# A change to a kernel

A Trainium2 kernel in raw Bass. Each change is traced through the code before it is run; then its result is given, and at the end why.

## The inputs

From the reference program:

~~~python
D_MODEL = 1024
BATCH = 1
SEQ = 512
DEPTH = 2
N_MIXERS = 2
RMS_EPS = 1e-6
LN_EPS = 1e-5
CHUNK = 128
A_WIDTH = 2 * D_MODEL
A_GROUPS = 8
A_GROUP_DIM = A_WIDTH // A_GROUPS
B_WIDTH = 3 * D_MODEL // 2
B_HEADS = 12
B_HEAD_DIM = B_WIDTH // B_HEADS
CONV_WIDTH = 4
RG_C = 8.0
N_A_LAYERS = (DEPTH + 1) // 2
N_B_LAYERS = DEPTH // 2
DEPTH_2 = 1
N_MEM = 256
EPS = 1e-6
FOX_HEADS = 8
FOX_HEAD_DIM = 64
FOX_WIDTH = FOX_HEADS * FOX_HEAD_DIM
Q_BLOCK = 128
GDN_HEADS = 4
GDN_HEAD_DIM = 128
GDN_WIDTH = GDN_HEADS * GDN_HEAD_DIM
CHUNK_2 = 64
MIX_WIDTH = FOX_WIDTH + GDN_WIDTH
IN_PROJ_SIZES = (FOX_WIDTH, FOX_WIDTH, FOX_WIDTH, FOX_HEADS,
                 GDN_WIDTH, GDN_WIDTH, GDN_WIDTH, GDN_WIDTH, GDN_HEADS, GDN_HEADS)
IN_PROJ_WIDTH = sum(IN_PROJ_SIZES)
SPLIT_POINTS = tuple(np.cumsum(IN_PROJ_SIZES)[:-1].tolist())
MEM_HEADS = 4
MEM_HEAD_DIM = D_MODEL // MEM_HEADS
D_FF = 2816
FFN_RESIDUAL_WEIGHT = 0.5
_drawn_inputs = setup_inputs
def setup_inputs(seed=0):
    out = dict(first_inputs(seed))
    for name, value in second_inputs(seed + 1).items():
        if name != "x":
            out[name + "_2"] = value
    return out
def setup_inputs(seed=0):
    import zlib
    import numpy as np
    out = dict(_drawn_inputs(seed))
    spreads = {}
    factors = {'a_ln_w': 3.056,
     'a_ln_b': 7.842,
     'b_gate_a_b': 8.0,
     'b_gate_x_b': 8.0,
     'ffn1_pre_norm_2': 3.209,
     'ffn1_post_norm_2': 4.552,
     'gdn_out_norm_2': 5.106,
     'mix_post_norm_2': 4.205,
     'mem_pre_norm_2': 4.91,
     'mem_kv_norm_2': 3.409,
     'mem_post_norm_2': 17.773,
     'ffn2_pre_norm_2': 87.209,
     'ffn2_post_norm_2': 158.943}
    for name, (base, spread) in spreads.items():
        noise = np.random.default_rng([zlib.crc32(name.encode()), seed]).standard_normal(out[name].shape)
        drawn = base * np.exp(spread * noise) if base else spread * noise
        out[name] = __import__('jax').numpy.asarray(drawn.astype(out[name].dtype))
    for name, factor in factors.items():
        out[name] = (out[name] * factor).astype(out[name].dtype)
    return out
~~~

## The kernel

This version passes the check below. Parts that the changes do not touch are left out, as marked.

~~~python
from contextlib import ExitStack
import numpy as np
import concourse.bass as bass
from concourse import mybir
F32 = mybir.dt.float32
F32R = mybir.dt.float32r
I32 = mybir.dt.int32
ALU = mybir.AluOpType
ACT = mybir.ActivationFunctionType
AX = mybir.AxisListType
P = 128
SEQ = 512
# ... lines 13 to 22 left out
FOXH, FOXD = 8, 64
GH, GD = 4, 128
CH = 64
# ... lines 26 to 32 left out
SLOT = (0, 6, 12, 17)
RMAX = 22
# ... lines 35 to 45 left out
    _at += _n
NVEC = _at
class Phase:
    def __init__(self, name, rounds, tiles):
        self.name, self.rounds, self.tiles = name, rounds, tiles
        self.units = UNITS[tiles]
        self.base = 0
    def used(self, r, j):
        return 4 * (self.base + r) + j + 1
PHASES = [
    Phase("a_v", 8, 16), Phase("a_ug", 16, 16), Phase("a_out", 8, 16),
    Phase("b_in", 12, 16), Phase("b_out", 8, 12),
    Phase("ffn1_up", 22, 16), Phase("ffn1_down", 8, 22),
    Phase("mem_k", 4, 16), Phase("fox_v", 2, 16), Phase("small", 2, 4), Phase("fox_qk", 4, 16),
    Phase("gdn_qkv", 6, 16), Phase("gdn_z", 2, 16), Phase("mix_out", 4, 16), Phase("mem_v", 4, 16), Phase("mem_q", 4, 16), Phase("mem_o", 4, 16),
    Phase("ffn2_up", 22, 16), Phase("ffn2_down", 8, 22),
]
PH = {ph.name: ph for ph in PHASES}
def number(phases):
    base = 0
    for ph in phases:
# ... lines 67 to 79 stand in the diff
                body(pair * 2 + parity, parity, pair)
# ... lines 81 to 86 stand in the diff
        eng.sem_inc(passed, 1)
def _members(kind, *parts):
    return [(f"{name}_{kind}", n) for name, n in parts]
STATS = ("s0", 1), ("s1", 1), ("s2", 1), ("s2b", 1), ("m", 1), ("f1", 1), ("s3", 1), ("mx", 1), ("s4", 1), ("mo", 1), ("s5", 1), ("f2", 1)
SPLITS = ("s0", KD), ("s1", KD), ("s2", KD), ("m", KD), ("s3", KD), ("m2", KD), ("s4", KD), ("s5", KD)
SQUARES = ("s0", KD), ("s1", KD), ("s2", 2 * KD), ("m", KD), ("s3", KD), ("s4", KD), ("s5", KD)
BRANCHES = ("f1", KD), ("mx", KD), ("mo", KD), ("f2", KD)
FFNS = ("a", KA), ("ffn1", KF), ("ffn2", KF)
SHARED = [
    _members("sum", *(s for s in STATS if s[0] != "s2b")), _members("diag", *STATS), _members("rows", *STATS), _members("rb", *STATS),
    _members("hi", *SPLITS), _members("lo", *SPLITS), _members("sq", *SQUARES), _members("added", *SQUARES),
    *(_members(kind, *BRANCHES) for kind in ("f", "sq", "added")),
    _members("x", ("f1", KD), ("mx", KD), ("mo", KD - 3), ("f2", KD - 3)),
    *(_members(kind, *FFNS) for kind in ("tg", "tu", "y", "yh", "yl")),
    _members("sg", *FFNS[1:]), _members("neg", ("lam", 1), ("rows", 1)), _members("exp", ("lam", 1), ("rows", 1)),
    *(_members(kind, ("gl", 2 * GH), ("go", GH)) for kind in ("sq", "sums", "diags", "spread", "scaled")),
    *([(f"b_{b}", n * KB), (f"g_{g}", n * 3 * GH)] for b, g, n in (("xb", "xb", 1), ("xc0", "c0", 1), ("taps", "taps", 2), ("xc", "conv", 1))),
    *(_members(kind, ("fx", FOXH * TOK), ("ma", MH * TOK)) for kind in ("s", "nm", "e", "p", "t", "pt")),
    [("causal", 2), ("masks", 28)], [("b_thg", KB), ("g_th", 4 * GH)], [("b_sg", KB), ("fx_r", FOXH * TOK)],
    [("raw_first0", 16), ("mem_in", 32)], [("raw_first1", 16), ("stored", 16 * KD)],
# ... lines 107 to 121 left out
    def due(self, name, value):
        return self(name), value + self.start.get(name, 0)
class Chain:
    def __init__(self, eng, sem):
        self.eng, self.sem, self.at, self.n = eng, sem, 0, 0
    def __call__(self, instruction):
        instruction.then_inc(self.sem, 1)
        self.at = self.at + 1
        self.n += 1
        self.eng.wait_ge(self.sem, self.at)
def first(r):
    return isinstance(r, int) and r == 0
def build(nc, dram, out, phases=PHASES, dump=None):
# ... lines 135 to 137 left out
    with ctx:
        base = 16640
        def place(name, at_kib, shape, dt=F32):
            return nc.alloc_sbuf_tensor_at(name, [P] + shape, dt, offset=base + int(at_kib * KIB))
# ... lines 142 to 146 left out
        RAW = place("raw_weights", 144, [2, RMAX, P])
        WH = place("weights_hi", 166, [RMAX, P], F32R)
# ... lines 149 to 157 left out
        def vec(name, k=0):
            return V_[:, bass.ds(VEC[name] + k, 1)] if not isinstance(k, int) else V_[:, VEC[name] + k:VEC[name] + k + 1]
        PS = [ctx.enter_context(nc.psum_tensor(f"bank{i}", [P, SEQ], F32))[:, :] for i in range(8)]
        S = Sems(nc, ctx)
        due = S.due
        units_ready, units_used = S("units_ready"), S("units_used")
        def wait(eng, sem, value):
            wait_alone(eng, sem, value, S("scalar_passed") if eng is nc.scalar else S("gpsimd_passed"))
# ... lines 166 to 177 left out
        B_XB = place("b_xb", YAT + 62, [2, SEQ + 8])
        B_XC = place("b_xc", YAT + 66.5, [2, SEQ])
        B_TG = place("b_tg", YAT + 70.5, [2, SEQ])
        B_TMP = place("b_temps", YAT + 74.5, [10, SEQ])
        Y_H = place("ffn_y_hi", YAT, [KF, SEQ], F32R)
        Y_L = place("ffn_y_lo", YAT + 44, [KF, SEQ], F32R)
        def sp_loads(sp):
            for ph in phases:
                src = dram[ph.name]
                def body(r, parity, pair, ph=ph, src=src):
                    if isinstance(r, int) and ph.base + r == 0:
                        at = 0
                        for j, n in enumerate(ph.units):
                            sp.dma_start(RAW[:, 0, at:at + n, :].rearrange("p t n -> p (t n)"), src[0][:, at * P:(at + n) * P]).then_inc(S(f"raw_first{j}"), 16)
                            at += n
                        return
                    if not (isinstance(r, int) and ph.base + r < 2):
                        sp.wait_ge(units_ready, 4 * (ph.base - 1) + 4 * r)
                    sp.dma_start(RAW[:, parity, 0:ph.tiles, :].rearrange("p t n -> p (t n)"), src[r]).then_inc(S(f"raw{parity}"), 16)
                rounds(sp, ph, body)
        def split_unit(pool, ph, r, j, parity):
# ... lines 199 to 209 stand in the diff
            for ph in phases:
                if ph.name == "gdn_qkv":
                    pool_fox(pool)
                if ph.name in ("gdn_qkv", "gdn_z"):
                    continue
                after_first = None
                if ph.name == "a_ug":
                    pool_causal_w_s(pool)
                elif ph.name == "fox_qk":
                    pool_causal_mask(pool)
                elif ph.name == "mix_out":
                    pool_fox_lo(pool)
                    pool_levels(pool)
                    pool_gates(pool)
                elif ph.name == "ffn2_up":
                    after_first = lambda: pool_residuals(pool, "mo", "mem_post", 1.0, F2)
                def body(r, parity, pair, ph=ph, after_first=after_first):
                    very_first = isinstance(r, int) and ph.base + r == 0
                    if not very_first:
                        loaded(pool, ph, parity, pair)
                    for j in range(4):
                        if very_first:
                            pool.wait_ge(*due(f"raw_first{j}", 16))
                        split_unit(pool, ph, r, j, parity)
                    if first(r) and after_first:
                        after_first()
                rounds(pool, ph, body)
        def feature_tile(pe, ph, r, js, ps, xh, xl, ready=None):
            k, last_k = 0, sum(ph.units[j] for j in js) - 1
            for j in js:
                pe.wait_ge(units_ready, ph.used(r, j))
                for t in range(ph.units[j]):
                    if ready:
                        ready(k)
                    wh, wl = WH[:, SLOT[j] + t, :], WL[:, SLOT[j] + t, :]
# ... lines 245 to 248 left out
                last.then_inc(units_used, 1)
        def tile_pair(pe, ph, banks, xh, xl, ready):
            for k in range(KD):
                ready(k)
                for i in range(2):
# ... lines 254 to 256 left out
                    wh, wl = WH[:, SLOT[j] + t, :], WL[:, SLOT[j] + t, :]
# ... lines 258 to 260 left out
                    if j == 0 and t == 3:
                        last.then_inc(units_used, 1)
            last.then_inc(units_used, 3)
        def token_tiles(pe, ph, r, parity, banks, xh, xl, ready=None, free=None):
            for j in range(4):
# ... lines 266 to 269 left out
                wh = WH[:, SLOT[j]:SLOT[j] + 4, :].rearrange("p t n -> p (t n)")
                wl = WL[:, SLOT[j]:SLOT[j] + 4, :].rearrange("p t n -> p (t n)")
# ... lines 272 to 278 left out
                last.then_inc(units_used, 1)
        def bank_free(pe, name, r):
            if not (isinstance(r, int) and r < 2):
# ... lines 282 to 300 left out
        def dve_column(dve, step, name, ps, col, width, eps, n=TOK):
# ... lines 302 to 305 left out
        def dve_diag(dve, step, name, col, diag, n=TOK):
# ... lines 307 to 310 left out
        def act_split(act, name, k, parity, src, gain, ready, sq_scales=(None,)):
            ready()
            n = len(sq_scales)
            nc.scalar.activation(XH[:, k, :], src, ACT.Copy, scale=gain).then_inc(S(f"{name}_hi"), 1)
            for q, sc in enumerate(sq_scales):
                if not (isinstance(k, int) and k < 2):
                    wait(act, *due(f"{name}_added", (k - 1) * n))
                kw = {} if sc is None else {"scale": sc}
                nc.scalar.activation(T[:, 2 * q + parity, :], src, ACT.Square, **kw).then_inc(S(f"{name}_sq"), 1)
        def dve_split(dve, name, k, parity, src, gain, accs):
# ... lines 321 to 323 left out
            for q, acc in enumerate(accs):
                dve.wait_ge(*due(f"{name}_sq", k * n + (q + 1)))
                sq = T[:, 2 * q + parity, :]
                if first(k):
# ... lines 328 to 332 left out
        def act_rows(act, name, ps, dst, n=SEQ):
            wait(act, *due(f"{name}_rows", 1))
            nc.scalar.activation(dst, ps[:, 0:n], ACT.Copy).then_inc(S(f"{name}_rb"), 1)
# ... lines 336 to 339 left out
        def act_setup(act):
# ... lines 341 to 346 left out
            wait(act, *due("vecs_in", 16))
            for k in range(KD):
                act_split(act, "s0", k, k % 2, A_X[:, k, :], vec("norm0", k), lambda: wait(act, *due(f"x_in{k // 2}", 16)))
# ... lines 350 to 358 left out
        def pool_setup(pool):
            nc.gpsimd.memset(IDENT[:, :], 0.0).then_inc(S("ident"), 1)
            pool.wait_ge(*due("ident", 1))
            nc.gpsimd.affine_select(out=IDENT[:, :], in_=IDENT[:, :], compare_op=ALU.not_equal, fill=1.0, base=0,
                                    pattern=[[-1, P]], channel_multiplier=1).then_inc(S("ident"), 1)
        def pool_causal_w_s(pool):
            pool.wait_ge(*due("ws_in", 16))
            nc.gpsimd.affine_select(out=A_WS[:, :, :], in_=A_WS[:, :, :], compare_op=ALU.is_ge, fill=0.0, base=0,
                                    pattern=[[0, AG], [1, P]], channel_multiplier=-1).then_inc(S("ws_causal"), 1)
        def pe_a_v(pe):
            def body(r, parity, pair):
                def ready(k):
                    if isinstance(r, int) and r < 2:
                        pe.wait_ge(*due("s0_lo", k + 1))
                def free(i):
                    if not isinstance(r, int):
                        pe.wait_ge(*due("a_v_free", pair * 4 + (i - 3)))
                token_tiles(pe, PV, r, parity, PS[0:4], XH, XL, ready, free)
                if first(r):
                    pe.wait_ge(*due("ones", 1))
                    pe_sum(pe, "s0", ACC, PS[7])
                elif isinstance(r, int):
                    pe_spread(pe, "s0", DIAG, PS[6])
            rounds(pe, PV, body)
        def act_a_v(act):
            def body(r, parity, pair):
                if parity:
                    if isinstance(r, int):
                        wait(act, *due("s0_diag", 1))
                    wait(act, units_used, PV.used(r, 3))
                    for i in range(TOK):
                        nc.scalar.activation(A_V[:, i, bass.ds(pair * SEQ, SEQ)], PS[i], ACT.Gelu_apprx_tanh, scale=COL[:, i:i + 1]).then_inc(S("a_v_free"), 1)
                    if isinstance(r, int):
                        act_rows(act, "s0", PS[6], RB[:, :])
# ... lines 393 to 395 left out
            def body(r, parity, pair):
                if parity:
                    for i in range(TOK):
                        dve.wait_ge(*due("a_v_free", pair * 4 + (i + 1)))
                        step(nc.vector.bn_stats(BN[:, i, pair, :], A_V[:, i, bass.ds(pair * SEQ, SEQ)]))
# ... lines 401 to 406 left out
        def pe_a_ug(pe):
# ... lines 408 to 412 left out
            def body(r, parity, pair):
                for i, read in enumerate(("a_tu", "a_tg")):
                    bank_free(pe, read, r)
                    feature_tile(pe, PU, r, (2 * i, 2 * i + 1), PS[2 * parity + i], XH, XL)
                pe.wait_ge(*due("a_vn", r + 1))
                if not (isinstance(r, int) and r < 2):
                    pe.wait_ge(*due("a_s_read", r - 1))
                elif first(r):
                    pe.wait_ge(*due("ws_sums_copied", 2))
                for n in range(TOK):
                    last = nc.tensor.matmul(PS[4 + parity][:, n * P:(n + 1) * P], A_VN[:, parity, n, :], A_WS[:, pair, :], start=True, stop=True)
                last.then_inc(S("a_spatial"), 1)
            rounds(pe, PU, body)
        def act_a_ug(act):
            for half in range(2):
                wait(act, *due("ws_sums", half + 1))
                nc.scalar.activation(A_RS[:, 4 * half:4 * half + 4, :].rearrange("p g t -> p (g t)"), PS[4 + half], ACT.Copy).then_inc(S("ws_sums_copied"), 1)
            def body(r, parity, pair):
                wait(act, *due("a_tu", r + 1))
                nc.scalar.activation(T[:, 3, :], T[:, 0, :], ACT.Gelu_apprx_tanh).then_inc(S("a_gu"), 1)
                wait(act, *due("a_tg", r + 1))
                nc.scalar.activation(T[:, 4, :], T[:, 1, :], ACT.Tanh, scale=0.5).then_inc(S("a_th"), 1)
                wait(act, *due("a_y", r + 1))
                nc.scalar.activation(A_YH[:, r, :], T[:, 5, :], ACT.Copy).then_inc(S("a_yh"), 1)
            rounds(act, PU, body)
        def dve_a_ug(dve, step):
# ... lines 439 to 441 left out
            def body(r, parity, pair):
                if not (isinstance(r, int) and r < 2):
# ... lines 444 to 447 left out
                dve.wait_ge(units_used, PU.used(r, 1))
                nc.vector.tensor_tensor(T[:, 0, :], PS[2 * parity], RB[:, :], ALU.mult).then_inc(S("a_tu"), 1)
                dve.wait_ge(units_used, PU.used(r, 3))
# ... lines 451 to 466 left out
        def pe_a_out(pe):
            pe.wait_ge(*due("a_tg", PU.rounds))
            def body(r, parity, pair):
                bank_free(pe, "a_x", r)
                feature_tile(pe, PO, r, range(4), PS[parity], A_YH, A_YL,
                             (lambda k: pe.wait_ge(*due("a_yl", k + 1))) if first(r) else None)
            rounds(pe, PO, body)
        def act_a_out(act):
            wait(act, *due("a_yl", KA))
            act.dma_start(X[:, :, :], dram["x"]).then_inc(S("x_again"), 16)
            rounds(act, PO, lambda r, parity, pair: act_split(
                act, "s1", r, parity, X[:, r, :], vec("norm1", r), lambda: wait(act, *due("a_x", r + 1))))
        def dve_a_out(dve, step):
            dve.wait_ge(*due("x_again", 16))
            def body(r, parity, pair):
                dve.wait_ge(units_used, PO.used(r, 3))
                nc.vector.tensor_tensor(X[:, r, :], PS[parity], X[:, r, :], ALU.add).then_inc(S("a_x"), 1)
                dve_split(dve, "s1", r, parity, X[:, r, :], vec("norm1", r), [ACC])
            rounds(dve, PO, body)
        PB, PBO = PH["b_in"], PH["b_out"]
# ... lines 487 to 502 left out
        def act_exp_neg(act, name, e):
            wait(act, *due(f"{name}_neg", 1))
# ... lines 505 to 518 left out
        def act_b_loads(act):
            wait(act, units_used, PO.used(PO.rounds - 1, 3))
            act.dma_start(B_GW[:, :, :, :].rearrange("p h g n -> p (h g n)"), dram["b_gates"]).then_inc(S("gates_in"), 16)
        XB0 = 8
        def pe_b_in(pe):
            def gates(r, parity):
                pe.wait_ge(*due("b_xc", r + 1))
                pe.wait_ge(*due("b_stage", r + 1))
                if not (isinstance(r, int) and r < 2):
# ... lines 528 to 530 left out
            def body(r, parity, pair):
                if first(r):
                    pe.wait_ge(*due("a_x", PO.rounds))
                    tile_pair(pe, PB, PS[0:2], XH, XL, lambda k: pe.wait_ge(*due("s1_lo", k + 1)))
                    pe_sum(pe, "s1", ACC, PS[7])
                    return
                bank_free(pe, "b_xb", r)
                feature_tile(pe, PB, r, (0, 1), PS[2 * parity], XH, XL)
                second = isinstance(r, int) and r == 1
                if second:
                    pe_spread(pe, "s1", DIAG, PS[6])
                else:
                    gates(r - 1, 1 - parity)
                bank_free(pe, "b_tg", r)
                feature_tile(pe, PB, r, (2, 3), PS[2 * parity + 1], XH, XL)
                if second:
                    gates(0, 0)
            rounds(pe, PB, body)
            gates(PB.rounds - 1, 1)
        TR_, TL_, A2_, TI_, SQ_, THG, Y_, BT_, H_ = (B_TMP[:, i, :] for i in (0, 2, 3, 4, 5, 6, 7, 8, 9))
        A_OF = (T[:, 0, :], T[:, 1, :])
        def act_b_in(act):
            def gate_activations(r, parity):
                wait(act, *due("b_gates", 2 * r + 1))
                if not first(r):
                    wait(act, *due("b_m2", r))
                nc.scalar.activation(TR_, PS[4 + 2 * parity], ACT.Tanh, scale=0.5, bias=HBA[:, bass.ds(r, 1)]).then_inc(S("b_thr"), 1)
                wait(act, *due("b_gates", 2 * r + 2))
                nc.scalar.activation(TI_, PS[5 + 2 * parity], ACT.Tanh, scale=0.5, bias=HBX[:, bass.ds(r, 1)]).then_inc(S("b_thi"), 1)
                wait(act, *due("b_thr", r + 1))
                if not (isinstance(r, int) and r < 2):
                    wait(act, *due("b_scan", r - 1))
                nc.scalar.activation(A_OF[parity], TR_, ACT.Exp, scale=N4[:, bass.ds(r, 1)], bias=N4[:, bass.ds(r, 1)]).then_inc(S("b_a"), 1)
                nc.scalar.activation(TL_, TR_, ACT.Tanh, scale=P4[:, bass.ds(r, 1)], bias=P4[:, bass.ds(r, 1)]).then_inc(S("b_tl"), 1)
                wait(act, *due("b_a", r + 1))
                nc.scalar.activation(A2_, A_OF[parity], ACT.Square).then_inc(S("b_a2"), 1)
            def round_y(r):
                wait(act, *due("b_y", r + 1))
                nc.scalar.activation(B_YH[:, r, :], Y_, ACT.Copy).then_inc(S("b_yh"), 1)
            def side_and_root(r, parity):
                wait(act, *due("b_tg", r + 1))
                if not first(r):
                    wait(act, *due("b_sg", r))
                nc.scalar.activation(THG, B_TG[:, parity, :], ACT.Tanh, scale=0.5).then_inc(S("b_thg"), 1)
                wait(act, *due("b_m2", r + 1))
                if not first(r):
                    wait(act, *due("b_scan", r))
                nc.scalar.activation(SQ_, A2_, ACT.Sqrt).then_inc(S("b_mult"), 1)
            def body(r, parity, pair):
                if first(r):
                    wait(act, *due("gates_in", 16))
                    act_rows(act, "s1", PS[6], RB[:, :])
                wait(act, *due("b_xb", r + 1))
                nc.scalar.activation(B_XC[:, parity, :], B_XB[:, parity, XB0:XB0 + SEQ], ACT.Identity,
                                     scale=V_[:, bass.ds(VEC["conv"] + 3 * KB + r, 1)], bias=V_[:, bass.ds(VEC["conv_b"] + r, 1)]).then_inc(S("b_xc0"), 1)
# ... lines 586 to 597 stand in the diff
            side_and_root(last, 1)
            round_y(last)
        def dve_b_in(dve, step):
            dve_column(dve, step, "s1", PS[7][:, 0:4], COL, D, RMS_EPS)
            dve_diag(dve, step, "s1", COL, DIAG)
            def side(r, parity):
                dve.wait_ge(units_used, PB.used(r, 3))
                nc.vector.tensor_tensor(B_TG[:, parity, :], PS[2 * parity + 1], RB[:, :], ALU.mult).then_inc(S("b_tg"), 1)
            def conv(r, parity):
                dve.wait_ge(*due("b_xc0", r + 1))
                for tap in range(3):
                    tapped = nc.vector.scalar_tensor_tensor(
                        out=B_XC[:, parity, :], in0=B_XB[:, parity, XB0 - 3 + tap:XB0 - 3 + tap + SEQ],
                        scalar=V_[:, bass.ds(VEC["conv"] + tap * KB + r, 1)], in1=B_XC[:, parity, :], op0=ALU.mult, op1=ALU.add)
                    if tap < 2:
                        tapped.then_inc(S("b_taps"), 1)
                        dve.wait_ge(*due("b_taps", 2 * r + (tap + 1)))
                tapped.then_inc(S("b_xc"), 1)
                dve.wait_ge(*due("b_xc", r + 1))
            def scan(r, parity):
                if not first(r):
# ... lines 619 to 636 left out
            def side_gate(r, parity):
                if not first(r):
# ... lines 639 to 641 left out
            def body(r, parity, pair):
                if first(r):
                    dve.wait_ge(*due("s1_rb", 1))
                dve.wait_ge(units_used, PB.used(r, 1))
                nc.vector.tensor_tensor(B_XB[:, parity, XB0:XB0 + SEQ], PS[2 * parity], RB[:, :], ALU.mult).then_inc(S("b_xb"), 1)
                second = isinstance(r, int) and r == 1
                if not first(r):
                    side(r - 1, 1 - parity)
                    if not second:
                        scan(r - 2, parity)
                conv(r, parity)
                if not first(r):
                    input_term(r - 1, 1 - parity)
                    if not second:
                        low_y(r - 2)
                    root_term(r - 1)
                    side_gate(r - 1, 1 - parity)
            nc.vector.memset(B_XB[:, :, 0:8], 0.0).then_inc(S("b_pad"), 1)
            rounds(dve, PB, body)
            last = PB.rounds - 1
# ... lines 662 to 669 left out
        def pe_b_out(pe):
            def products(bank, j, ts):
                for t in ts:
                    k = 3 * j + t
                    pe.wait_ge(*due("b_yl", k + 1))
                    wh, wl = WH[:, SLOT[j] + t, :], WL[:, SLOT[j] + t, :]
# ... lines 676 to 679 left out
            def body(r, parity, pair):
                if first(r):
                    pe.wait_ge(*due("b_tg", PB.rounds - 1))
                    for j in range(3):
                        pe.wait_ge(units_ready, PBO.used(0, j))
                        products(PS[0], j, range(3)).then_inc(units_used, 1)
                    pe.wait_ge(units_ready, PBO.used(0, 3))
                    products(PS[0], 3, range(2))
                elif isinstance(r, int) and r == 1:
                    for j in range(3):
                        pe.wait_ge(units_ready, PBO.used(1, j))
                        products(PS[1], j, range(3))
                    products(PS[0], 3, range(2, 3)).then_inc(units_used, 4)
                    pe.wait_ge(units_ready, PBO.used(1, 3))
                    products(PS[1], 3, range(3)).then_inc(units_used, 1)
                else:
                    bank_free(pe, "b_x", r)
                    feature_tile(pe, PBO, r, range(4), PS[parity], B_YH, B_YL)
            rounds(pe, PBO, body)
        def act_b_out(act):
            rounds(act, PBO, lambda r, parity, pair: act_split(
                act, "s2", r, parity, X[:, r, :], NG[:, bass.ds(r, 1)], lambda: wait(act, *due("b_x", r + 1)),
                (None, vec("normf", r))))
        def dve_b_out(dve, step):
            def body(r, parity, pair):
                dve.wait_ge(units_used, PBO.used(r, 3))
                nc.vector.tensor_tensor(X[:, r, :], PS[parity], X[:, r, :], ALU.add).then_inc(S("b_x"), 1)
                dve.wait_ge(*due("b_x", r + 1))
                dve_split(dve, "s2", r, parity, X[:, r, :], NG[:, bass.ds(r, 1)], [ACC, ACC2])
            rounds(dve, PBO, body)
        def pe_ffn_up(pe, f, stat, before_bank, after_sum):
            ph = PH[f"{f}_up"]
            def body(r, parity, pair):
                if first(r):
                    pe.wait_ge(*due(before_bank[0], before_bank[1]))
                    tile_pair(pe, ph, PS[0:2], XH, XL, lambda k: pe.wait_ge(*due(f"{stat}_lo", k + 1)))
                    after_sum(0)
                    return
                for i, read in enumerate((f"{f}_tg", f"{f}_tu")):
                    bank_free(pe, read, r)
                    feature_tile(pe, ph, r, (2 * i, 2 * i + 1), PS[2 * parity + i], XH, XL)
                    if isinstance(r, int) and r == 1 and i == 0:
                        after_sum(1)
            rounds(pe, ph, body)
        def act_ffn_up(act, f):
            ph = PH[f"{f}_up"]
            def body(r, parity, pair):
                wait(act, *due(f"{f}_tg", r + 1))
                nc.scalar.activation(T[:, 2, :], T[:, 0, :], ACT.Silu).then_inc(S(f"{f}_sg"), 1)
                wait(act, *due(f"{f}_y", r + 1))
                nc.scalar.activation(Y_H[:, r, :], T[:, 3, :], ACT.Copy).then_inc(S(f"{f}_yh"), 1)
            rounds(act, ph, body)
        def dve_ffn_up(dve, step, f):
            ph = PH[f"{f}_up"]
            def body(r, parity, pair):
                dve.wait_ge(units_used, ph.used(r, 1))
                nc.vector.tensor_tensor(T[:, 0, :], PS[2 * parity], RB[:, :], ALU.mult).then_inc(S(f"{f}_tg"), 1)
                dve.wait_ge(units_used, ph.used(r, 3))
                nc.vector.tensor_tensor(T[:, 1, :], PS[2 * parity + 1], RB[:, :], ALU.mult).then_inc(S(f"{f}_tu"), 1)
                dve.wait_ge(*due(f"{f}_tu", r + 1))
                dve.wait_ge(*due(f"{f}_sg", r + 1))
                nc.vector.tensor_tensor(T[:, 3, :], T[:, 1, :], T[:, 2, :], ALU.mult).then_inc(S(f"{f}_y"), 1)
                dve.wait_ge(*due(f"{f}_yh", r + 1))
                nc.vector.tensor_tensor(Y_L[:, r, :], T[:, 3, :], Y_H[:, r, :].bitcast(F32), ALU.subtract).then_inc(S(f"{f}_yl"), 1)
            rounds(dve, ph, body)
        def act_branch_tile(act, n, k, parity, src, to=F):
            nc.scalar.activation(to[:, k, :], src, ACT.Copy).then_inc(S(f"{n}_f"), 1)
            if not (isinstance(k, int) and k < 2):
                wait(act, *due(f"{n}_added", k - 1))
            nc.scalar.activation(T[:, parity, :], src, ACT.Square).then_inc(S(f"{n}_sq"), 1)
        def dve_branch_tile(dve, n, k, parity):
            dve.wait_ge(*due(f"{n}_sq", k + 1))
            if first(k):
# ... lines 753 to 756 left out
        def pe_ffn_down(pe, f, n, after=None):
            ph = PH[f"{f}_down"]
            def body(r, parity, pair):
                if first(r):
                    pe.wait_ge(*due(f"{f}_tu", PH[f"{f}_up"].rounds))
                bank_free(pe, f"{n}_sq", r)
                feature_tile(pe, ph, r, range(4), PS[parity], Y_H, Y_L,
                             (lambda k: pe.wait_ge(*due(f"{f}_yl", k + 1))) if first(r) else None)
                if after and isinstance(r, int):
                    after(r)
            rounds(pe, ph, body)
        def act_ffn_down(act, f, n, after=None):
            ph = PH[f"{f}_down"]
            def body(r, parity, pair):
                wait(act, units_used, ph.used(r, 3))
                act_branch_tile(act, n, r, parity, PS[parity])
                if after and isinstance(r, int):
                    after(r)
            rounds(act, ph, body)
        def dve_ffn_down(dve, step, f, n, after=None):
            def body(r, parity, pair):
                dve_branch_tile(dve, n, r, parity)
                if after and isinstance(r, int):
                    after(r)
# ... lines 781 to 783 left out
        def dve_residual(dve, step, n, k, gain, weight, f, pooled=False):
# ... lines 785 to 800 left out
        def x_ready(n, k, pooled):
# ... lines 802 to 805 left out
            return due(f"{n}_x", k + 1 - sum(q < k for q in POOL_TILES))
        def dve_join(dve, step, n, gain, weight, nxt, next_gain, f=F, pooled=False):
# ... lines 808 to 813 left out
        def act_join(act, n, nxt, next_gain, before=None, pooled=False):
            for k in range(KD):
                if before:
                    before(k)
                act_split(act, nxt, k, k % 2, X[:, k, :], vec(next_gain, k), lambda: wait(act, *x_ready(n, k, pooled)))
# ... lines 819 to 877 left out
        def act_mem_norm(act, r):
            if r == 1:
                act_rows(act, "m", PS[4], MROW, n=MEM)
                for k in range(KD):
                    act.wait_ge(*due("m_scaled", k + 1))
                    nc.scalar.activation(MK_HI[:, k, :], MK_RAW[:, k, :], ACT.Copy).then_inc(S("m_hi"), 1)
# ... lines 884 to 896 left out
        def pe_mem_keys(pe):
            def body(r, parity, pair):
                if first(r):
                    pe.wait_ge(*due("m_lo", KD))
                for i in range(2):
                    if not (isinstance(r, int) and r < 2):
                        pe.wait_ge(*due("mk", r * 2 + (i - 3)))
                    feature_tile(pe, PMK, r, (2 * i, 2 * i + 1), key_bank(2 * parity + i), MK_HI, MK_LO)
                if first(r):
                    pe_sum(pe, "f1", ACC, PS[7])
                elif isinstance(r, int) and r == 1:
                    pe_spread(pe, "f1", DIAG, PS[6])
            rounds(pe, PMK, body)
        def act_mem_key(act, k):
            act.wait_ge(units_used, PMK.used(k // 2, 2 * (k % 2) + 1))
            nc.scalar.activation(MKT[k], key_bank(k), ACT.Copy).then_inc(S("mk"), 1)
        def act_mem_keys(act):
# ... lines 914 to 916 left out
            def before(k):
                if k == 4:
                    act.wait_ge(units_used, PMK.used(3, 3))
# ... lines 920 to 939 left out
        def pool_causal_mask(pool):
            pool.wait_ge(units_used, PH["mem_k"].used(3, 3))
            nc.gpsimd.memset(CM, 0.0).then_inc(S("causal"), 1)
            pool.wait_ge(*due("causal", 1))
            nc.gpsimd.affine_select(out=CM, in_=CM, compare_op=ALU.is_ge, fill=-1e30, base=0, pattern=[[-1, P]], channel_multiplier=1).then_inc(S("causal"), 1)
        def pool_mask(pool, i):
# ... lines 946 to 950 left out
            def keep(m, op, pattern, base, cm, fill=0.0):
                done(nc.gpsimd.affine_select(out=m, in_=m, compare_op=op, fill=fill, base=base, pattern=pattern, channel_multiplier=cm))
# ... lines 953 to 966 left out
        def pe_mix_in(pe):
            def fox_v(r, parity, pair):
                if first(r):
# ... lines 970 to 972 left out
                if first(r):
# ... lines 974 to 977 left out
            for r in range(2):
                for j in range(4):
                    k = 4 * r + j
                    pe.wait_ge(units_ready, PSM.used(r, j))
                    wh, wl = WH[:, SLOT[j], :], WL[:, SLOT[j], :]
                    nc.tensor.matmul(PS[4], wh, XH[:, k, :], start=k == 0, stop=False)
                    nc.tensor.matmul(PS[4], wl, XH[:, k, :], start=False, stop=False)
                    nc.tensor.matmul(PS[4], wh, XL[:, k, :], start=False, stop=k == KD - 1).then_inc(units_used, 1)
            def fox_qk(r, parity, pair):
                if first(r):
# ... lines 988 to 996 left out
        def pe_mix_half(pe, t, half):
# ... lines 998 to 1007 left out
            for q in range(4):
                k = 4 * half + q
                wh, wl, ps = WH[:, SLOT[j] + q, :], WL[:, SLOT[j] + q, :], PS[5 + t % 2]
# ... lines 1011 to 1013 left out
            last.then_inc(units_used, 1)
        def dve_mix_read(dve, t):
            ph, r, i = mix_tile(t)
            dve.wait_ge(units_used, ph.used(r, 2 * i + 1))
# ... lines 1018 to 1038 left out
        def act_mix_start(act, t):
# ... lines 1040 to 1042 left out
            nc.scalar.activation(T[:, 2 + t % 2, :], G_XB[t % 2][:, 8:8 + SEQ], ACT.Copy, scale=vec("gconv", 3 * NCONV + t)).then_inc(S("g_c0"), 1)
# ... lines 1044 to 1050 left out
        def act_mix_in(act):
            act.wait_ge(*due("s3_diag", 1))
            act.wait_ge(units_used, PFV.used(1, 3))
            for i in range(TOK):
                nc.scalar.activation(FV[:, i, :], PS[i], ACT.Copy, scale=COL[:, i:i + 1]).then_inc(S("fv"), 1)
# ... lines 1056 to 1061 left out
            nc.scalar.activation(COLS[:, :, 0:100], PS[5].rearrange("p (t c) -> p t c", t=TOK)[:, :, 0:100], ACT.Copy).then_inc(S("cols"), 1)
# ... lines 1063 to 1067 left out
        def dve_mix_in(dve, step):
# ... lines 1069 to 1072 left out
            dve.wait_ge(units_used, PSM.used(1, 3))
# ... lines 1074 to 1093 left out
            def fox_qk(r, parity, pair):
                dve.wait_ge(units_used, PFQ.used(r, 1))
                nc.vector.scalar_tensor_tensor(out=FQ[:, r, :], in0=PS[2 * parity], scalar=FOXD ** -0.5, in1=RB[:, :], op0=ALU.mult, op1=ALU.mult).then_inc(S("fq"), 1)
                dve.wait_ge(units_used, PFQ.used(r, 3))
# ... lines 1098 to 1100 left out
        def row_of(pe, at, n, i, ps):
            sel = IDENT[at:at + n, at + i:at + i + 1].to_broadcast([n, P])
            return nc.tensor.matmul(ps, sel, R_[at:at + n, :], start=True, stop=True)
# ... lines 1104 to 1187 left out
        def act_fox(act):
            MXC, SUMC = SC[:, 0:32], SC[:, 32:64]
            for i in range(STEPS + 3):
                h, qt = divmod(i, TOK)
                if i < STEPS:
                    if qt == 0:
# ... lines 1194 to 1196 left out
                        nc.scalar.activation(T[:, h % 2, :], PS[7], ACT.Copy).then_inc(S("fx_rowc"), 1)
# ... lines 1198 to 1208 left out
                if 0 <= j < STEPS:
# ... lines 1210 to 1213 left out
                    nc.scalar.activation(FPT[:, jh % 2, 0:jq + 1, jq * P:(jq + 1) * P], PS[2 + j % 2][:, 0:(jq + 1) * P].rearrange("p (k q) -> p k q", q=P), ACT.Copy).then_inc(S("fx_pt"), 1)
# ... lines 1215 to 1217 left out
        def act_fox_out(act, m):
            act.wait_ge(*due("fx_o", 2 * m + 2))
            nc.scalar.activation(FQ[:, m, :], PS[4], ACT.Copy).then_inc(S("fx_oc"), 1)
        def act_fox_hi(act):
            act.wait_ge(units_used, PGZ.used(1, 3))
            act.wait_ge(*due("fx_oc", FOXH // 2))
            for m in range(FOXH // 2):
                nc.scalar.activation(XH[:, m, :], FQ[:, m, :], ACT.Copy).then_inc(S("fx_hi"), 1)
# ... lines 1226 to 1315 left out
        def act_gdn_products(act):
# ... lines 1317 to 1320 left out
            for h in range(GH):
                act.wait_ge(*due("g_row", h + 1))
                nc.scalar.activation(GR[:, h, :], PS[h % 2], ACT.Copy).then_inc(S("g_gr"), 1)
# ... lines 1324 to 1429 left out
        def act_levels(act):
            for m in range(TOK, TOK * len(LEVELS)):
# ... lines 1432 to 1434 left out
                nc.scalar.activation(T[:, m % TOK, :], PS[m % 2], ACT.Copy).then_inc(S("g_uc"), 1)
# ... lines 1436 to 1454 left out
        def pe_chunks(pe):
# ... lines 1456 to 1472 left out
            for i in range(NCHUNK):
# ... lines 1474 to 1484 left out
                for h in range(GH):
                    at = h * P + CH * (i % 2)
                    nc.tensor.matmul(PS[2 + p % 2][:, at:at + CH], GST[:, i % 2, h * P:(h + 1) * P], GQKV[:, h, i * CH:(i + 1) * CH], start=i % 2 == 0 and h == 0, stop=False)
# ... lines 1488 to 1510 left out
        def act_chunks(act):
            for p in range(TOK):
                act.wait_ge(*due("g_w", p + 1))
                nc.scalar.activation(GWN[:, p, :], PS[p % 2], ACT.Copy, scale=-1.0).then_inc(S("g_wn"), 1)
                act.wait_ge(*due("g_uraw", p + 1))
                nc.scalar.activation(GU_[:, p, :], PS[2 + p % 2], ACT.Copy).then_inc(S("g_uu"), 1)
            for p in range(TOK):
                act.wait_ge(*due("c_o", p + 1))
                nc.scalar.activation(GO[:, :, tile_of(p)], heads(PS[2 + p % 2]), ACT.Copy).then_inc(S("c_oc"), 1)
# ... lines 1520 to 1523 left out
            for h in range(GH):
                act.wait_ge(*due("go_scaled", h + 1))
                nc.scalar.activation(XH[:, 4 + h, :], T[:, 4 + h % 2, :], ACT.Copy).then_inc(S("mx_hi"), 1)
# ... lines 1527 to 1564 left out
        def pe_branch(pe, ph, n, ready=None):
            def body(r, parity, pair):
                for i in range(2):
                    if not (isinstance(r, int) and r < 2):
                        pe.wait_ge(*due(f"{n}_sq", r * 2 + (i - 3)))
                    feature_tile(pe, ph, r, (2 * i, 2 * i + 1), PS[2 * parity + i], XH, XL, ready if first(r) and i == 0 else None)
            rounds(pe, ph, body)
        def act_branch(act, ph, n, to):
            def body(r, parity, pair):
                for i in range(2):
                    wait(act, units_used, ph.used(r, 2 * i + 1))
                    if not (isinstance(r, int) and r == 0):
                        wait(act, *due(f"{n}_added", r * 2 + (i - 1)))
                    nc.scalar.activation(to[:, r * 2 + i, :], PS[2 * parity + i], ACT.Copy).then_inc(S(f"{n}_f"), 1)
                    nc.scalar.activation(T[:, i, :], PS[2 * parity + i], ACT.Square).then_inc(S(f"{n}_sq"), 1)
            rounds(act, ph, body)
        def dve_branch(dve, ph, n):
            def body(r, parity, pair):
                for i in range(2):
                    dve.wait_ge(*due(f"{n}_sq", r * 2 + (i + 1)))
                    if first(r) and i == 0:
                        nc.vector.tensor_copy(ACC, T[:, i, :]).then_inc(S(f"{n}_added"), 1)
                    else:
                        dve.wait_ge(*due(f"{n}_added", r * 2 + i))
                        nc.vector.tensor_tensor(ACC, ACC, T[:, i, :], ALU.add).then_inc(S(f"{n}_added"), 1)
            rounds(dve, ph, body)
        def act_mem_prepare(act):
            act.wait_ge(units_used, PMO.used(0, 0))
            act.dma_start(MRAW[:, :, :], dram["mem"]).then_inc(S("mem_in"), 16)
            act.wait_ge(*due("mem_in", 32))
            for k in range(KD):
                nc.scalar.activation(MXH[:, k, :], MRAW[:, k, :], ACT.Copy, scale=vec("mem_kv", k)).then_inc(S("m2_hi"), 1)
# ... lines 1597 to 1601 left out
        def pe_mem_kv(pe):
            def values(r, parity, pair):
                if first(r):
                    pe.wait_ge(*due("m2_lo", KD))
                def free(i):
                    if not (isinstance(r, int) and r < 2):
                        pe.wait_ge(*due("mv", pair * 2 + (i - 1)))
                token_tiles(pe, PMV, r, parity, PS[4:6], MXH, MXL, None, free)
                if first(r):
                    pe_sum(pe, "mx", ACC, PS[7])
                elif isinstance(r, int) and r == 1:
                    pe_spread(pe, "mx", DIAG, PS[6])
            rounds(pe, PMV, values)
            def queries(r, parity, pair):
                if first(r):
# ... lines 1617 to 1620 left out
                for i in range(2):
                    if not (isinstance(r, int) and r < 2):
                        pe.wait_ge(*due("mq", r * 2 + (i - 3)))
                    feature_tile(pe, PMQ, r, (2 * i, 2 * i + 1), PS[2 * parity + i], XH, XL)
                    if isinstance(r, int) and r == 1 and i == 0:
                        pe_spread(pe, "s4", DIAG, PS[6])
            rounds(pe, PMQ, queries)
        def act_mem_kv(act):
            def values(n):
                act.wait_ge(units_used, PMV.used(2 * n + 1, 3))
                for i in range(KM):
                    nc.scalar.activation(MVR[:, i, n * SEQ:(n + 1) * SEQ], PS[4 + i], ACT.Copy, scale=MCOL[:, i:i + 1]).then_inc(S("mv"), 1)
# ... lines 1633 to 1636 left out
        def dve_mem_kv(dve, step):
# ... lines 1638 to 1643 left out
            def queries(r, parity, pair):
                for i in range(2):
                    dve.wait_ge(units_used, PMQ.used(r, 2 * i + 1))
# ... lines 1647 to 1676 left out
        def act_mem_attention(act):
            MXC, SUMC = SC[:, 0:32], SC[:, 32:64]
            for i in range(MSTEPS + 4):
# ... lines 1680 to 1686 left out
                if 0 <= j < MSTEPS:
# ... lines 1688 to 1691 left out
                    nc.scalar.activation(MPT[:, jh % 2, :, tile_of(jq)], PS[2 + j % 2][:, 0:MEM].rearrange("p (k q) -> p k q", q=P), ACT.Copy).then_inc(S("ma_pt"), 1)
# ... lines 1693 to 1697 left out
        def act_mem_hi(act, t):
            act.wait_ge(*due("ma_o", t + 1))
            nc.scalar.activation(XH[:, t, :], PS[4 + t % 2], ACT.Copy).then_inc(S("ma_hi"), 1)
# ... lines 1701 to 1866 left out
def layout(i):
# ... lines 1868 to 1876 left out
    a["b_in"] = _tiles(w, [(m, KB + m) for m in range(KB)])
# ... lines 1878 to 1884 left out
    FOX, GDN = FOXH * FOXD, GH * GD
    at = np.cumsum([0, FOX, FOX, FOX, FOXH, GDN, GDN, GDN, GDN, GH, GH])
    part = [w[:, at[n]:at[n + 1]] for n in range(10)]
# ... lines 1888 to 1927 left out
~~~

## The check

Each version is built for the chip and then run in the instruction-level simulator with its race detector on. The run must end, and the outputs must be finite and agree with the reference within bounds. A version can fail by a data race, a semaphore race, a deadlock, NaN or inf, wrong values, a read of memory that it has not written, or a refusal by the build. The simulator fills memory that was never written with NaN and refuses most reads of bytes that still belong to an earlier tile.

## Change 1, to the kernel above

~~~diff
--- before.py
+++ after.py
@@ -67,13 +67,13 @@
         ph.base = base
         base += ph.rounds
         assert ph.rounds % 2 == 0
-def rounds(eng, ph, body, step=None):
+def rounds(eng, ph, body, step=None, last_apart=False):
     before = step.n if step else 0
     for parity in range(2):
         body(parity, parity, 0)
     if ph.rounds > 2:
         per_pair = step.n - before if step else 0
-        with eng.Fori(1, ph.rounds // 2) as pair:
+        with eng.Fori(1, ph.rounds // 2 - last_apart) as pair:
             if per_pair:
                 step.at = pair * per_pair + before
             for parity in range(2):
@@ -81,6 +81,9 @@
         if step:
             assert step.n == before + 2 * per_pair, "a pair's steps differ from the peeled pair's"
             step.at = step.n = before + per_pair * (ph.rounds // 2)
+        if last_apart:
+            for parity in range(2):
+                body(ph.rounds - 2 + parity, parity, ph.rounds // 2 - 1)
 def wait_alone(eng, sem, value, passed):
     eng.wait_ge(sem, value)
     if not isinstance(value, int):
@@ -199,11 +202,21 @@
             n, at = ph.units[j], sum(ph.units[:j])
             hi, lo = WH[:, SLOT[j]:SLOT[j] + n, :], WL[:, SLOT[j]:SLOT[j] + n, :]
             raw = RAW[:, parity, at:at + n, :]
-            if not (isinstance(r, int) and ph.base + r == 0):
-                wait(pool, units_used, 4 * (ph.base - 1) + j + 1 + 4 * r)
-            nc.gpsimd.tensor_scalar(hi, raw, 1.0, 0.0, ALU.mult, ALU.add).then_inc(S("units_hi"), 1)
+            if not act_rounds_hi(ph, r, j):
+                if not (isinstance(r, int) and ph.base + r == 0):
+                    wait(pool, units_used, 4 * (ph.base - 1) + j + 1 + 4 * r)
+                nc.gpsimd.tensor_scalar(hi, raw, 1.0, 0.0, ALU.mult, ALU.add).then_inc(S("units_hi"), 1)
             pool.wait_ge(*due("units_hi", 4 * ph.base + j + 1 + 4 * r))
             nc.gpsimd.tensor_tensor(lo, raw, hi.bitcast(F32), ALU.subtract).then_inc(units_ready, 1)
+        def act_rounds_hi(ph, r, j):
+            return ph.name == "b_in" and j < 2 and not first(r)
+        def act_unit_hi(act, ph, r, j, parity, pair):
+            n, at = ph.units[j], sum(ph.units[:j])
+            if j == 0:
+                wait(act, *due(f"raw{parity}", pair * 16 + (8 * ph.base + 16 * parity)))
+            wait(act, units_used, 4 * (ph.base - 1) + j + 1 + 4 * r)
+            wait(act, S("units_hi"), 4 * ph.base + j + 4 * r)
+            nc.scalar.activation(WH[:, SLOT[j]:SLOT[j] + n, :], RAW[:, parity, at:at + n, :], ACT.Copy).then_inc(S("units_hi"), 1)
         def loaded(pool, ph, parity, pair):
             pool.wait_ge(*due(f"raw{parity}", pair * 16 + (8 * ph.base + 16 * parity)))
         def pool_split(pool):
@@ -586,12 +599,15 @@
                 if not (isinstance(r, int) and r < 2):
                     wait(act, *due("b_gates", 2 * r - 2))
                 nc.scalar.activation(B_ST[:, parity, :, :], B_GW[:, r, :, :], ACT.Copy).then_inc(S("b_stage"), 1)
+                if not (isinstance(r, int) and r == PB.rounds - 1):
+                    for j in range(2):
+                        act_unit_hi(act, PB, r + 1, j, 1 - parity, pair + parity)
                 if not first(r):
                     gate_activations(r - 1, 1 - parity)
                     if not (isinstance(r, int) and r == 1):
                         round_y(r - 2)
                     side_and_root(r - 1, 1 - parity)
-            rounds(act, PB, body)
+            rounds(act, PB, body, last_apart=True)
             last = PB.rounds - 1
             round_y(last - 1)
             gate_activations(last, 1)
~~~

### Trace

1. The diff, hunk by hunk.
 - Hunk 1, `rounds`: new keyword `last_apart`. The loop becomes `Fori(1, ph.rounds // 2 - last_apart)`.
 - Hunk 2, `rounds`: with `last_apart`, two bodies follow the loop with integer `r` = rounds-2 and rounds-1 and pair rounds//2-1.
 - Hunk 3, `split_unit`: GpSimd skips its `units_used` wait and `hi` write where `act_rounds_hi` is true (`b_in`, j < 2, r not 0). The new `act_unit_hi` makes that write of `WH` from `RAW` on ScalarE, and increments `units_hi`. It waits on `raw{parity}`, `units_used` and `units_hi`.
 - Hunk 4, `act_b_in`: after `b_stage`, body r calls `act_unit_hi` for round r+1, units 0 and 1, except at r = 11. The call to `rounds` now sets `last_apart=True`.

2. Loop shape. `b_in` has 12 rounds. The peeled bodies are r = 0, 1; the loop runs pairs 1..4, so r = 2..9; the tail gives r = 10, 11 with pair 5. All 12 are covered once. Other callers have `last_apart=False`, and `6 - False` is 6, so their loops are unchanged. `r` = 10 and 11 as integers meet only tests such as `r < 2`, `r == 1` and `r == PB.rounds - 1` in the printed ACT body, all with the right result. This hunk is sound.

3. Are the indices of `act_unit_hi` right? The call passes `r + 1`, `1 - parity`, `pair + parity`. For r = 4 (parity 0, pair 2) it names round 5, parity 1, pair 2. For r = 5 it names round 6, parity 0, pair 3. Both match. With the full phase list the base is 8+16+8 = 32. The raw wait for round 1 is 0 + 8·32 + 16 = 272 on `raw1`. Global round 33 is the 17th odd one, so 17·16 = 272. For round 2 it is 16 + 256 = 272 on `raw0`; global round 34 is raw0's 17th load, since round 0 uses the `raw_first` semaphores. Both agree with `loaded`.

4. Can two producers of `units_hi` make a semaphore race? For (r+1, 0) ACT waits until `units_hi` reaches 4·base + 4·(r+1), which is every earlier unit. For j = 1 it waits for one more, its own. GpSimd's (r+1, 2) write comes after its wait for j = 1, `units_hi` at 4·base + 2 + 4·(r+1). The increments are therefore in one chain. That closes it, as far as printed; the `S` start table is partly left out, and `units_hi` is in no printed `SHARED` group.

5. Memory order. `WH` is overwritten after `wait(act, units_used, 4 * (ph.base - 1) + j + 1 + 4 * r)`. For round 1, unit 0 that is 4·31 + 1 + 4 = 129, which equals `PB.used(0, 0)`, so PE has read the old unit. GpSimd's `lo` write comes after the `units_hi` that ACT raises, so it inherits that order. SP reloads `RAW` after `units_ready`, which comes after `lo`, which comes after ACT's read. An ACT Copy from an fp32 SBUF operand to an F32R one is already what `act_split` does for `XH`, and the Trainium skill lets ScalarE read and write SBUF. No race appears here.

6. Does progress hold in a middle trip? Take ACT body r = 4, which calls for round 5. Before that ACT waits `b_xb` at 5. DVE makes that after `units_used` reaches `PB.used(4, 1)`, so the `units_used` waits for (4, 0) and (4, 1) are already met. The `units_hi` wait needs GpSimd's (4, 2) and (4, 3), which need PE's (3, 2) and (3, 3); PE passed those before (4, 0). PE's path to them involves `gates(2)`, whose `b_stage` came from ACT body 2. The steady state moves, as far as the printed lines show; the bank wait in `gates` is left out.

7. Does progress hold at the first trip? ACT body 0 is, in program order:
 - `wait(act, *due("gates_in", 16))`;
 - `act_rows(act, "s1", PS[6], RB[:, :])`, which begins `wait(act, *due(f"{name}_rows", 1))`;
 - `wait(act, *due("b_xb", r + 1))`;
 - the `b_xc0` activation, the `b_stage` copy, and only then `act_unit_hi(act, PB, 1, 0, 1, 0)`.

 The question is what raises `s1_rows`. PE's `b_in` body 0 runs `tile_pair` and `pe_sum(pe, "s1", ACC, PS[7])` and returns. The spread into `PS[6]` is in body 1:
 `feature_tile(pe, PB, r, (0, 1), PS[2 * parity], XH, XL)` and afterwards `if second: pe_spread(pe, "s1", DIAG, PS[6])`.
 The body of `pe_spread` is left out, but it is the only printed call that fills `PS[6]` for s1, the bank that `act_rows` copies.

8. What does `feature_tile` of round 1 need? It opens with `pe.wait_ge(units_ready, ph.used(r, j))`; for (1, 0) that is 4·33 + 1 = 133. `units_ready` is raised to 133 by GpSimd's `tensor_tensor(lo, ...)` for round 1, unit 0. That follows `pool.wait_ge(*due("units_hi", 4 * ph.base + j + 1 + 4 * r))`, that is 128 + 1 + 4 = 133.

9. Who raises `units_hi` from 132 to 133? In the kernel before the change, GpSimd itself, in the line just above. Now `act_rounds_hi` returns true for `b_in`, j = 0, r = 1: it exempts only `first(r)`, which is r = 0. GpSimd skips it, and the one producer is ACT's `act_unit_hi`, which sits behind `act_rows` in ACT body 0.

10. The cycle, closed by hand:
 - ACT waits for `s1_rows`.
 - PE raises it after `feature_tile` of (1, 0) and (1, 1), and is stopped at `units_ready` 133.
 - GpSimd raises that after `units_hi` 133, and is stopped there.
 - ACT raises `units_hi` to 133 after passing `s1_rows`.

 No instruction outside these three breaks it. DVE's first body waits for `s1_rb`, which `act_rows` raises, so `b_xb` at 1 is also never written; this is a second arm of the same wait. SP's loads go on only until `units_ready` stops them. A queue runs its waits in order: the Trainium skill's PSUM page calls the ScalarE and GpSimdE queues strict FIFO, and the tensor engine page allows TensorE only to pull weight loads ahead, with matmuls in program order. So ACT cannot reach `act_unit_hi` early, and PE cannot run the spread before tile (1, 0).

11. Could another increment satisfy the `s1_rows` wait? `_members("rows", *STATS)` shares one semaphore over the stats. `due` adds the member's start, so that an earlier stat's count does not meet this wait. The lines that fill `start` are left out, but if s0's increment met it, the unchanged kernel would copy `PS[6]` before the spread, and RB would hold s0's row. Later stats come after this point in PE's program.

12. Weighing. The loop split, the raw counts, the `units_hi` chain and the reuse of `WH` and `RAW` hold. The first trip does not: round 1's units 0 and 1 are rounded by an engine that first waits for something PE makes only after using them. The cycle involves no timing and is met on every schedule, before any output is written. The forecast is that the run stops in a deadlock at the start of `b_in`.

Verdict before the run: it deadlocks (chance of passing: 3 in 100).

### Result

The version deadlocked.

~~~text
DeadlockException: Deadlock detected!
simulate(): machine quiescent with 49 timeline(s) still parked — deadlock:
  core 0 I-1006: parked on SemWait { wait: SyncWait { sync_type: semaphore, id: 111, ant_name: Some("units_hi"), wait_mode: sem_ge_imm, wait_value: Some(133), wait_reg: None }, receive_overhead_ns: 35 }
  core 0 I-10401: parked on SemWait { wait: SyncWait { sync_type: semaphore, id: 131, ant_name: Some("s0_rb"), wait_mode: sem_ge_imm, wait_value: Some(2), wait_reg: None }, receive_overhead_ns: 11 }
  core 0 I-12784: parked on SemWait { wait: SyncWait { sync_type: semaphore, id: 100, ant_name: Some("units_ready"), wait_mode: sem_ge_reg, wait_value: None, wait_reg: Some("SP_tmp_259") }, receive_overhead_ns: 0 }
  core 0 I-3510: parked on SemWait { wait: SyncWait { sync_type: semaphore, id: 100, ant_name: Some("units_ready"), wait_mode: sem_ge_imm, wait_value: Some(133), wait_reg: None }, receive_overhead_ns: 29 }
[cut]
~~~

## Trying a fix

Step 10 found this cycle: `units_hi` 133 parks GpSimd and `units_ready` 133 parks PE. `s0_rb` 2 is DVE's `s1_rb` wait on the shared semaphore. ACT's own line is cut. ACT must round round 1's units before `act_rows`, which keeps that work on ScalarE.

~~~diff
--- before.py
+++ after.py
@@ -593,4 +593,6 @@
                 if first(r):
                     wait(act, *due("gates_in", 16))
+                    for j in range(2):
+                        act_unit_hi(act, PB, 1, j, 1, 0)
                     act_rows(act, "s1", PS[6], RB[:, :])
                 wait(act, *due("b_xb", r + 1))
@@ -600,5 +602,5 @@
                     wait(act, *due("b_gates", 2 * r - 2))
                 nc.scalar.activation(B_ST[:, parity, :, :], B_GW[:, r, :, :], ACT.Copy).then_inc(S("b_stage"), 1)
-                if not (isinstance(r, int) and r == PB.rounds - 1):
+                if not (isinstance(r, int) and r in (0, PB.rounds - 1)):
                     for j in range(2):
                         act_unit_hi(act, PB, r + 1, j, 1 - parity, pair + parity)
~~~

Before `act_rows`, ACT needs `raw1` 272, `units_used` 129 and 130, and `units_hi` 132 and 133. SP, PE's `tile_pair` and GpSimd's round 0 supply all but the last, which is ACT's own increment; none needs `s1_rows`. Tile (1, 0) and the spread can then run. Each unit is still rounded once. The remaining risk is a later round, where left-out bank waits or the race detector's view of the two `units_hi` producers could show a hidden fault. Chance of passing: 86 in 100.

The patched version passed the check.

The pass confirms that both hunks together break the cycle; neither was tested alone, and the patched version was not run on a chip. The patch cures the fault and keeps all of the change. `act_rows` now follows round 0's unit releases, which its sum needed anyway. "ACT must round" is too strong: GpSimd could do it, as before the change. Calling `s0_rb` 2 DVE's wait is likely only, since `start`'s filling is left out.

## Why change 1 failed

The rule comes from the code: an increment must not stand, in its engine's order, behind a wait that needs it. Before the change GpSimd rounded these units itself, which kept PE independent of ScalarE there. A chip would hang too, since the waits are semaphore waits in the program and the skill's PSUM page makes the ScalarE and GpSimd queues strict FIFO (not run).

The trace in hindsight. The forecast was right. Steps 7 to 10 decided it, and they hold. Step 7 rested on the unseen body of `pe_spread`, and steps 4 and 11 on the unseen filling of `start`; the parked `s0_rb` wait for 2 fits step 11's reading that starts are added. The open doubt of step 6, the hidden bank wait in `gates`, is settled for the simulator: the patched version keeps the ScalarE calls of bodies 1 to 10 where change 1 put them, and passes. The same pass supports steps 2 to 5 on the loop split, the counts and the memory order.

To carry over. When a producer moves to another engine, list every wait ahead of it in that engine's program, for each peeled round as well as for the loop, and check that none needs, directly or through other engines, an increment that this engine makes only later; a steady-state trip alone does not show a cycle in a peeled round.
